# A change to a kernel

A Trainium2 kernel in raw Bass for eight cores. Each change is traced through the code before it is run; then its result is given, and at the end why.

## The inputs

From the reference program:

~~~python
D_MODEL = 1024
BATCH = 8
SEQ = 2048
DEPTH = 1
DEC_BATCH = 128
DEC_SEQ = 1
PAST_LEN = 16384
PAGE_SIZE = 128
POOL_WINDOWS = (2, 4, 8, 16)
N_POOL_GROUPS = len(POOL_WINDOWS)
POOL_WIDTH = D_MODEL // 2
POOL_GROUP = POOL_WIDTH // N_POOL_GROUPS
POOL_STATE = max(POOL_WINDOWS) - 1
GMLP_WIDTH = D_MODEL // 2
N_GMLP_GROUPS = 4
GMLP_GROUP = GMLP_WIDTH // N_GMLP_GROUPS
CHUNK = 128
D_FF = -(-8 * D_MODEL // (3 * 256)) * 256
IN_WIDTH = POOL_WIDTH + 2 * GMLP_WIDTH + 2 * D_MODEL
EPS = 1e-6
kernel_name = "pool_gmlp_gated_hybrid_step"
def setup_inputs(seed: int = 0) -> dict:
    key = jax.random.key(seed)
    ks = jax.random.split(key, 20)
    f32 = jnp.float32
    def nrm(k, shape, scale):
        return jax.random.normal(k, shape, f32) * scale
    def gain(k, shape):
        return 1.0 + 0.02 * jax.random.normal(k, shape, f32)
    return {
        "x_prompt": nrm(ks[0], (BATCH, SEQ, D_MODEL), 1.0),
        "x_sample": nrm(ks[1], (DEC_BATCH, DEC_SEQ, D_MODEL), 1.0),
        "state_pool": nrm(ks[2], (DEPTH, DEC_BATCH, POOL_STATE, POOL_WIDTH), 1.0),
        "w_in": nrm(ks[3], (DEPTH, D_MODEL, IN_WIDTH), D_MODEL ** -0.5),
        "g_mix": gain(ks[4], (DEPTH, D_MODEL)),
        "w_pool": nrm(ks[5], (DEPTH, N_POOL_GROUPS, POOL_GROUP, POOL_GROUP), POOL_GROUP ** -0.5),
        "s_pool": gain(ks[6], (DEPTH, POOL_WIDTH)),
        "w_s": nrm(ks[7], (DEPTH, N_GMLP_GROUPS, CHUNK, CHUNK), CHUNK ** -0.5),
        "b_s": gain(ks[8], (DEPTH, N_GMLP_GROUPS, CHUNK)),
        "g_v": gain(ks[9], (DEPTH, GMLP_WIDTH)),
        "w_pool_out": nrm(ks[10], (DEPTH, POOL_WIDTH, D_MODEL), POOL_WIDTH ** -0.5),
        "w_gmlp_out": nrm(ks[11], (DEPTH, GMLP_WIDTH, D_MODEL), GMLP_WIDTH ** -0.5),
        "w_out": nrm(ks[12], (DEPTH, D_MODEL, D_MODEL), D_MODEL ** -0.5),
        "g_ffn": gain(ks[13], (DEPTH, D_MODEL)),
        "w_gate": nrm(ks[14], (DEPTH, D_MODEL, D_FF), D_MODEL ** -0.5),
        "w_up": nrm(ks[15], (DEPTH, D_MODEL, D_FF), D_MODEL ** -0.5),
        "w_down": nrm(ks[16], (DEPTH, D_FF, D_MODEL), D_FF ** -0.5),
        "g_final": gain(ks[17], (D_MODEL,)),
    }
~~~

## The kernel

This version passes the check below. Parts that the changes do not touch are left out, as marked.

~~~python
import numpy as np
from contextlib import ExitStack
import concourse.bass as bass
import concourse.mybir as mybir
from concourse.bass_utils import run_bass_kernel_spmd
F32 = mybir.dt.float32
F16 = mybir.dt.float16
AF = mybir.ActivationFunctionType
ALU = mybir.AluOpType
D = 1024
DFF = 2816
NF = DFF // 128
SEQ = 2048
NSMP = 16
NCORES = 8
NT = SEQ // 128
TOK = SEQ + NSMP
EPS = 1e-6
XW = 1032
NBANK = 8
ENGS = ('sp', 'pool', 'act', 'dve', 'pe')
NFA = 10
HTOK = TOK // 2
NJ = 3
WJ = HTOK // NJ
NXS = 6
GRAN = 16
LAG = 3000.0
HSL = 1000.0
ENTER = 650.0
LAND = 750.0
C_ID = 0
C_GT = 128
C_BS = 136
C_SM = C_BS + 512
C_IC = C_SM
C_SP = C_IC + 64
C_W00 = C_SP + 4
C_B0 = C_W00 + 4
C_GVT = C_B0 + 4
C_MASK = C_GVT + 4
C_WS = C_MASK + 128
C_STB = C_WS + 512
C_WP = C_STB + 1024
C_SEL = C_WP + 512
C_GV = C_SEL + 128
C_GF = C_GV + 512
C_GN = C_GF + 1024
C_ALL = C_GN + 1024
def unit_list():
    u = []
# ... lines 52 to 55 left out
    for d in range(8):
        if d % 2 == 0:
            u.append(('go', d // 2))
        u += [('ga', d), ('gb', d)]
    u += [('wo', k) for k in range(8)]
    for f in range(NF):
        u += [('wg', f), ('wu', f), ('wd', f)]
    return u
UNITS = unit_list()
UIDX = {u: i for i, u in enumerate(UNITS)}
class PT:
    def __init__(self):
        self.bank = None
        self.ops = []
        self.lw = None
        self.rd = []
class PV:
    def __init__(self, pt, fn):
        self.pt = pt
        self.fn = fn
# ... lines 76 to 78 left out
class Rings:
    def __init__(self):
        self.t = 0.0
        self.q = [[], []]
        self.gate = [0.0, 0.0]
        self.pend = []
    def left(self, i):
        return sum(x[0] * x[1] for x in self.q[i])
    def enter(self, o):
        i = 1 if o.eng == 'pool' else 0
        if not self.q[i]:
            self.gate[i] = self.t + (LAG if self.q[1 - i] else 0.0)
        self.q[i].append([o.nbytes[0], o.nbytes[1], o])
    def add(self, t, o):
        self.pend.append((t, o.i, o))
        self.pend.sort()
    def step(self, limit):
        while True:
            while self.pend and self.pend[0][0] <= self.t:
                self.enter(self.pend.pop(0)[2])
# ... lines 99 to 136 left out
class Prog:
    def __init__(self, PS):
        self.PS = PS
        self.ops = []
        self.lw = {}
        self.rd = {}
        self.gc = {}
        self.untracked = set()
    def r(self, x):
        return x.fn(self.PS[x.pt.bank]) if isinstance(x, PV) else x
# ... lines 147 to 158 left out
        base = int(ap.offset) % dims[0][0]
# ... lines 160 to 167 left out
    def add(self, eng, fn, reads=(), writes=(), dur=100.0, lat=100.0, prio=0.0, dma=None, nbytes=0,
# ... lines 169 to 171 left out
        o.eng, o.fn, o.dur, o.lat, o.prio, o.dma, o.nbytes = eng, fn, dur, lat, prio, dma, nbytes
# ... lines 173 to 220 left out
        return o
    def schedule(self, bank_free0):
        ops = self.ops
        for o in ops:
# ... lines 225 to 239 left out
        def est(o, ready):
            t = max(free[o.eng], ready)
            if o.alloc:
                fb = [bank_free[b] for b in range(NBANK) if bank_pt[b] is None]
                if len(fb) < len(o.alloc):
                    return None
                t = max(t, sorted(fb)[len(o.alloc) - 1])
            return t
        nleft = len(ops)
        def release(o):
            for s in o.succs:
                q = ops[s]
                q.npred -= 1
                if q.npred == 0:
                    rd = 0.0
                    for p in q.preds:
                        if q.eng == 'pe' and ops[p].eng == 'pe':
                            rd = max(rd, ops[p].end)
                        else:
                            rd = max(rd, ops[p].done)
                    cand[q.eng].append((rd + q.margin, s))
# ... lines 261 to 376 left out
    def run(self, eng, e, sems):
        for o in self.order[eng]:
            for (sk, val) in o.waits:
                e.wait_ge(sems[sk], val)
            ins = o.fn(e)
            if o.dma is not None:
                ins.then_inc(sems[o.dma], 16)
            else:
                ins.then_inc(sems['E_' + eng], 1)
def nfree(ap):
    n = 1
    for (_, c) in list(ap.ap)[1:]:
        n *= int(c)
    return n
def build_nc():
    nc = bass.Bass("TRN2", target_bir_lowering=False, dynamic_dma_scratch_size=4096)
    def din(name, shape):
        return nc.dram_tensor(name, list(shape), F32, kind="ExternalInput").ap()
    def dout(name, shape):
        return nc.dram_tensor(name, list(shape), F32, kind="ExternalOutput").ap()
# ... lines 397 to 406 left out
    xd = nc.dram_tensor("xd", [SEQ, D], F32, kind="Internal").ap()
    st3 = st.rearrange("(b k) c -> b k c", k=15)
    es = ExitStack()
    with es:
        def sb(name, shape, dt):
            return es.enter_context(nc.sbuf_tensor(name, list(shape), dt))
# ... lines 413 to 417 left out
        X = sb("X", [128, NXS + 1, XW], F32)
        Fr = sb("Fr", [128, 4472], F32)
# ... lines 420 to 422 left out
        NCOL = 72
# ... lines 424 to 433 left out
        gT = idg[:, 128:136]
# ... lines 435 to 453 left out
        def mt(n):
            a = Mr[:, mo[0]:mo[0] + n]
            mo[0] += n
            return a
# ... lines 458 to 464 left out
        bs_repf = mt(256).bitcast(F16)
        bs_rep = bs_repf.rearrange("p (g i) -> p g i", g=4)
        wsb = mt(528)
        bs_row = wsb[:, 0:512]
        ones = nout[:, 384:512]
        AB = mt(1088).rearrange("p (a t) -> p a t", a=2)
# ... lines 471 to 473 left out
        mgo = M16[:, 17408:17408 + 4096].rearrange("p (g c) -> p g c", g=4)
# ... lines 475 to 478 left out
        hb = [Sx[:, 8 * HTOK + i * 1032:8 * HTOK + i * 1032 + 1024] for i in range(4)]
# ... lines 480 to 482 left out
        PS = [es.enter_context(nc.psum_tensor("ps%d" % i, [128, 512], F32)) for i in range(NBANK)]
        P = Prog(PS)
        P.untracked.add('junk')
        def mm(pt, sl, pairs, prio, start=True, stop=True, after=(), more=False):
            out = PV(pt, sl)
            n = nfree(pairs[0][1])
            rd = [x for pr in pairs for x in pr]
            def fn(e):
                ap = P.r(out)
                ins = None
                for i, (l, rr) in enumerate(pairs):
                    ins = e.matmul(out=ap, lhsT=l, rhs=rr, start=(start and i == 0),
                                   stop=(stop and i == len(pairs) - 1), skip_group_check=more)
                return ins
            f = 4.0 if pairs[0][1].dtype == F32 else 1.0
            per = max(25.0, n / 2.4 * f + 2.5)
            return P.add('pe', fn, reads=rd, writes=[out], dur=per * len(pairs), lat=140.0, prio=prio, after=after)
        def pe_multi(pt, items, prio, per, reads, nmm):
            out = PV(pt, lambda p: p[:, :])
            return P.add('pe', lambda e: items(e, PS[pt.bank]), reads=reads, writes=[out],
                         dur=per * nmm, lat=140.0, prio=prio)
        def act(out, in_, func, prio, scale=1.0, accum=None, n=None):
            reads = [in_] + ([scale] if not isinstance(scale, float) else [])
            writes = [out] + ([accum] if accum is not None else [])
            def fn(e):
                kw = {}
                if accum is not None:
                    kw['accum_out'] = accum
                return e.activation(out=P.r(out), in_=P.r(in_), func=func, scale=scale, **kw)
# ... lines 512 to 516 left out
        def vdur(n, per):
            return n * per + 65.0
        def vtt(out, a, b, op, prio, n, eng='dve', per=1.04, margin=0.0):
            return P.add(eng, lambda e: e.tensor_tensor(out=P.r(out), in0=P.r(a), in1=P.r(b), op=op),
                         reads=[a, b], writes=[out], dur=vdur(n, per), lat=145.0, prio=prio, margin=margin)
        def vhh(out, a, b, op, prio, n, margin=0.0):
            return vtt(out, a, b, op, prio, n, per=0.52, margin=margin)
        def vstt(out, a, sc, b, op0, op1, prio, n):
            rd = [a, b] + ([sc] if not isinstance(sc, float) else [])
            return P.add('dve', lambda e: e.scalar_tensor_tensor(out=P.r(out), in0=P.r(a), scalar=sc,
                                                                 in1=P.r(b), op0=op0, op1=op1),
                         reads=rd, writes=[out], dur=vdur(n, 1.04) + 65.0, lat=145.0, prio=prio)
        def vts(out, a, s1, s2, op0, op1, prio, n):
            rd = [a] + [s for s in (s1, s2) if s is not None and not isinstance(s, float)]
            return P.add('dve', lambda e: e.tensor_scalar(out=P.r(out), in0=P.r(a), scalar1=s1, scalar2=s2,
                                                          op0=op0, op1=op1),
                         reads=rd, writes=[out], dur=vdur(n, 0.6), lat=145.0, prio=prio)
        def vcopy(out, a, prio, n, eng='dve', per=0.6):
            return P.add(eng, lambda e: e.tensor_copy(out=P.r(out), in_=P.r(a)),
                         reads=[a], writes=[out], dur=vdur(n, per), lat=145.0, prio=prio)
        def memset(eng, ap, val, prio=-5.0):
            return P.add(eng, lambda e: e.memset(ap, val), writes=[ap], dur=vdur(nfree(ap), 1.04),
                         lat=145.0, prio=prio)
        def rows(n, b):
            return (max(1.0, n / 16.0), 45.0 + b * 0.04)
        def dma(q, out, in_, sem, nbytes, prio, after=(), tr=False):
            def fn(e):
                if tr:
                    return e.dma_start_transpose(out=out, in_=in_)
                return e.dma_start(out=out, in_=in_)
            return P.add(q, fn, reads=[in_], writes=[out],
                         dur=(570.0 if q == 'pool' else 450.0), lat=0.0, prio=prio, dma=sem, nbytes=nbytes,
                         after=after, margin=(300.0 if q == 'pool' else 0.0))
        where = {}
        def load(u, ap, sem, prio, after=()):
            where[u] = ap
            o_ = dma('pool', ap, wpk[UIDX[u], :, :], sem, rows(128, 4096), prio, after)
            o_.slack = HSL if prio < 0.35 else 0.0
            return o_
        def U(u):
            return where[u]
# ... lines 558 to 560 left out
        def xtile(t):
            return xt_of[t]
        x_dma = {}
        def xload(t, prio, after=()):
            s_ = xtile(t)
            if t < NT:
                o_ = dma('sp', slots[s_][:, 0:D], xp[t * 128:(t + 1) * 128, :], 'x%d' % s_, rows(128, 4096), prio, after)
            else:
                o_ = dma('sp', slots[s_][:NSMP, 0:D], xs[:, :], 'x%d' % s_, rows(16, 4096), prio, after)
            x_dma[t] = o_
        on = memset('dve', ones[0:1, :], 1.0, -9.0)
        xload(0, -10.0)
        dma('act', idg[:, :], cst[:, C_ID:C_ID + 136], 'c0', rows(128, 544), -9.9)
        dma('act', bs_row[0:1, :], cst[0:1, C_BS:C_BS + 512], 'c4', rows(1, 2048), -9.8)
        for t in range(1, NXS):
            xload(t, -10.0 + 0.1 * t)
        wd_ = {}
        for g in range(4):
            wd_[('a', g)] = load(('a', g), Sx[:, g * 1024:(g + 1) * 1024], 'w%d' % g, 0.1 + 0.01 * g)
        for k in range(4):
            wd_[('v', k)] = load(('v', k), Sx[:, 4 * HTOK + k * 1024:4 * HTOK + (k + 1) * 1024], 'w%d' % (4 + k),
                                 0.2 + 0.01 * k)
        for g in range(4):
            wd_[('u', g)] = load(('u', g), spare[:, g, :], 'w%d' % (8 + g), 0.3 + 0.01 * g)
        def cload(dst, c0, n, sem, prio, after, R=128):
            dma('sp', dst, cst[:R, c0:c0 + n], sem, rows(R, 4 * n), prio, after=[after])
        cload(cg, C_SM, 720, 'c3', -9.64, wd_[('a', 2)])
        cload(gv[:NSMP, :], C_GV, 512, 'c2', -9.61, wd_[('u', 2)], NSMP)
        cload(sgf, C_STB, 1664, 'c10', -1.2, wd_[('u', 3)])
        for g in range(4):
            wd_[('po', g)] = load(('po', g), mgo[:, g, :], 'w%d' % (12 + g), 0.4 + 0.01 * g, after=[wd_[('u', 1)]])
        zm = memset('dve', Pr[:, 0, 1408:2048], 0.0, -6.0)
        memset('dve', mhalf[:, :], -0.5)
# ... lines 594 to 597 left out
        vcopy(ident_b[:, :], ident_f, -5, 128)
        act(samT[0:1, 0:8], mhalf[0:1, 0:1].to_broadcast([1, 8]), AF.Square, -9.0, n=8)
        def spread(row, dst, n, prio, after=()):
            for c in range(0, n, 512):
                pt = PT()
                mm(pt, lambda p: p[:, :], [(ones[0:1, :], row[0:1, c:c + 512])], prio, after=after)
                vcopy(dst[:, c:c + 512], PV(pt, lambda p: p[:, :]), prio, 512, per=1.04)
        col = [0]
        def newcol():
            col[0] += 1
            return (col[0] % (NCOL // 4)) * 4
        def rstd(src, R, inv, prio):
            k = newcol()
            n = nfree(src)
            act(junk[:R, 0:n], src, AF.Square, prio, scale=inv, accum=ss[:R, k:k + 1], n=n)
            P.add('pool', lambda e: e.tensor_tensor(out=rs[:R, k:k + 1], in0=ss[:R, k:k + 1],
                                                    in1=mhalf[:R, 0:1], op=ALU.pow),
                  reads=[ss[:R, k:k + 1], mhalf[:R, :]], writes=[rs[:R, k:k + 1]],
                  dur=(560.0 if prio < 100.0 else 850.0), lat=(200.0 if prio < 100.0 else 300.0), prio=-6.0)
            return rs[:R, k:k + 1]
        hbn = [0]
        sca = lambda t: False
        def norm(t, grep, prio, xbar):
            R = 128 if t < NT else NSMP
            xt = slots[xtile(t)]
            r = rstd(xt[:R, 0:D + 1], R, 1.0 / 32.0, prio)
            hi = hbn[0] % len(hb)
            hbn[0] += 1
            if grep is None:
                if sca(t):
                    act(hb[hi][:R, :], xt[:R, 0:D], AF.Copy, prio, scale=r, n=D)
                else:
                    vts(hb[hi][:R, :], xt[:R, 0:D], r, None, ALU.mult, ALU.bypass, prio, D)
            elif grep.dtype == F16:
                act(hb[hi][:R, :], xt[:R, 0:D], AF.Copy, prio, scale=r, n=D)
                vhh(hb[hi][:R, :], hb[hi][:R, :], grep[:R, :], ALU.mult, prio, D)
            dst = hT[:, :, t * 128:t * 128 + R]
            if xbar:
                return dma('sp', dst, hb[hi][:R, :], 't%d' % hi, (64.0, 24.0) if R == 128 else (8.0, 24.0), prio, tr=True)
            pt = PT()
            def trf(e, ps):
                pb = ps[:, :].bitcast(F16).rearrange("p (k t) -> p k t", k=8)
                ins = None
                for kc in range(8):
                    ins = e.transpose(out=pb[:, kc, :R], in_=hb[hi][:R, kc * 128:(kc + 1) * 128],
                                      identity=ident_b[:R, :R])
                return ins
            pe_multi(pt, trf, prio, 57.0 if R == 128 else 25.0, [hb[hi][:R, :], ident_b[:R, :R]], 8)
            src = PV(pt, lambda p: p[:, :].bitcast(F16).rearrange("p (k t) -> p k t", k=8)[:, :, :R])
            if grep is None:
                return vtt(dst, src, gT.rearrange("p (k o) -> p k o", o=1).to_broadcast([128, 8, R]), ALU.mult, prio, 8 * R)
            return act(dst, src, AF.Copy, prio, n=8 * R)
        fv = [0]
        fu = [0]
        gelus = []
        sigs = []
        def table(func, done):
            o_ = act(tmp16[0:1, 0:8], mhalf[0:1, 0:1].to_broadcast([1, 8]), func, -8.0, n=8)
            o_.dur = 1400.0
            o_.preds = sorted(set(o_.preds) | set(q.i for q in done))
            return o_
        def follow(o_, pre):
            o_.preds = sorted(set(o_.preds) | {pre.i})
            return o_
        def a_stage(b, g, segs, prio):
            ai = g % 2
            for (c0, W) in segs:
                pt = PT()
                mm(pt, lambda p, W=W: p[:, :W],
                   [(U(('a', g))[:, k * 128:(k + 1) * 128], hT[:, k, c0:c0 + W]) for k in range(8)], prio)
                lo = 32 + c0 - b * 512
                act(AB[:, ai, lo:lo + W], PV(pt, lambda p, W=W: p[:, :W]), AF.Copy, prio)
        npp_pt = PT()
        def chain(b, g, prio):
            ai = g % 2
            w = 2 ** (g + 1)
            A = AB[:, ai, :]
            L = 512
            dst = pooled[:, g, b * L:(b + 1) * L]
            if g == 0:
                vtt(dst, A[:, 31:31 + L], A[:, 32:32 + L], ALU.subtract, prio, L)
                if b == 0:
                    P.add('dve', lambda e: e.memset(pooled[:, 0, 0:1], 0.0), writes=[pooled[:, 0, 0:1]],
                          dur=70.0, lat=145.0, prio=prio)
            else:
                n = L + w
                d0, d1 = A[:, 32 - w:32 + L], A[:, 32 - 2 * w:32 + L - w]
                W = wsb[:, 16 - w:16 + L]
                P.add('dve', lambda e: e.tensor_tensor_scan(out=W, data0=d0, data1=d1, initial=0.0,
                                                            op0=ALU.add, op1=ALU.subtract),
                      reads=[d0, d1], writes=[W], dur=vdur(n, 2.08), lat=145.0, prio=prio)
                vstt(dst, A[:, 32:32 + L], float(-w), wsb[:, 16:16 + L], ALU.mult, ALU.add, prio, L)
                if b == 0:
                    vtt(tmp16[:, :], wsb[:, 16:32], invcnt[:, g, :], ALU.mult, prio, 16)
                    vstt(pooled[:, g, 0:16], A[:, 32:48], float(-w), tmp16[:, :], ALU.mult, ALU.add, prio, 16)
            if b < 3:
                vcopy(halo[:, g, :], A[:, 16 + L:32 + L], prio, 16)
            else:
                def tr(e, ps):
                    return e.transpose(out=ps[:15, g * 128:(g + 1) * 128], in_=A[:, L + 17:L + 32],
                                       identity=ident_f)
                pe_multi(npp_pt, tr, prio, 230.0, [A[:, L + 17:L + 32], ident_f], 1)
        def chain_sample(g, prio):
            w = 2 ** (g + 1)
            pt = PT()
            mm(pt, lambda p: p[:, 0:NSMP],
               [(stb[:120, i, g * 128:(g + 1) * 128], sel[:120, i, g, :]) for i in range(2)], prio)
            vstt(pooled[:, g, SEQ:TOK], aTs[:, g, :], float(1 - w), PV(pt, lambda p: p[:, 0:NSMP]),
                 ALU.mult, ALU.add, prio, 16)
        def v_tile(t, prio):
            R = 128 if t < NT else NSMP
# ... lines 709 to 727 left out
        def u_sample(prio):
# ... lines 729 to 731 left out
            def um(e, p):
                ins = None
                for g in range(4):
                    for k in range(8):
                        ins = e.matmul(out=p[:, g * 16:(g + 1) * 16], lhsT=uw[g][:, k * 128:(k + 1) * 128], rhs=rh[k],
                                       start=(k == 0), stop=(k == 7))
                return ins
# ... lines 739 to 743 left out
            def trs(e, p):
                ins = None
                for g in range(4):
                    ins = e.transpose(out=p[:, :].bitcast(F16)[:, g * 16:(g + 1) * 16],
                                      in_=vtok[:NSMP, 8, g * 128:(g + 1) * 128], identity=ident_b[:NSMP, :NSMP])
                return ins
            pe_multi(ps, trs, prio, 60.0, [vtok[:NSMP, 8, :], ident_b[:NSMP, :NSMP]], 4)
            s4 = stmp.rearrange("p (g t) -> p g t", g=4)
            bc = lambda c: c.rearrange("p (g o) -> p g o", o=1).to_broadcast([128, 4, 16])
            vtt(s4, PV(ps, lambda p: p[:, :].bitcast(F16)[:, 0:64].rearrange("p (g t) -> p g t", g=4)), bc(w00rep),
                ALU.mult, prio, 64)
            vtt(s4, s4, bc(b0rep), ALU.add, prio, 64)
            vtt(sgT[:, :, SEQ:TOK], s4, fs.rearrange("p (g t) -> p g t", g=4), ALU.mult, prio, 64)
        def a_sample(prio):
            pt = PT()
            rh = [hT[:, k, SEQ:TOK] for k in range(8)]
            aw = [U(('a', g)) for g in range(4)]
            def am(e, p):
                ins = None
                for g in range(4):
                    for k in range(8):
                        ins = e.matmul(out=p[:, g * 16:(g + 1) * 16], lhsT=aw[g][:, k * 128:(k + 1) * 128], rhs=rh[k],
                                       start=(k == 0), stop=(k == 7))
                return ins
            pe_multi(pt, am, prio, 50.0, rh + aw, 32)
            act(aTs[:, :, :], PV(pt, lambda p: p[:, 0:64].rearrange("p (g t) -> p g t", g=4)), AF.Copy, prio, n=64)
        def u_stage(b, g, prio):
# ... lines 771 to 778 left out
            tl = [(4 * b + j) % 8 for j in range(4)]
            def spat(e, p):
                ins = None
                for j, tv in enumerate(tl):
                    ins = e.matmul(out=p[:, j * 128:(j + 1) * 128],
                                   lhsT=vtok[:, tv, g * 128:(g + 1) * 128], rhs=wsT[:, g, :],
                                   start=True, stop=True)
                return ins
            pe_multi(ps, spat, prio, 57.0, [vtok[:, tv, g * 128:(g + 1) * 128] for tv in tl] + [wsT[:, g, :]], 4)
            sv = PV(ps, lambda p: p[:, :].rearrange("p (j i) -> p j i", j=4))
            vstt(sv, sv, gvT[:, g:g + 1], bs_rep[:, g:g + 1, :].to_broadcast([128, 4, 128]), ALU.mult, ALU.add,
                 prio, 512)
            vtt(sgT[:, g, c0:c0 + W], Fb[:, fi, :W], PV(ps, lambda p: p[:, :]), ALU.mult, prio, 512)
        def xl(t):
            xload(t, -10.0 + 0.1 * t)
        for t in range(4):
            norm(t, None, -4.0 + 0.1 * t, False)
            xl(t + NXS)
        xl(NT)
        for g in range(4):
            vtt(wsT[:, g, :], ws_raw[:, g, :], mask, ALU.mult, 8.0, 128, margin=6000.0)
        spread(bs_row, bs_repf, 512, 21.0, [wd_[('a', 3)]])
        for b in range(4):
            base = 100.0 * b
            if b > 0:
                for t in range(4 * b, 4 * b + 4):
                    norm(t, None, base - 85.0 + 0.1 * (t % 4), False)
                    if t + NXS < NT:
                        xl(t + NXS)
            if b == 1:
                norm(NT, None, base + 15.0, False)
                for g in range(4):
                    vts(wpTb[:, g, :], wp_raw[:, g, :], spT[:, g:g + 1], None, ALU.mult, ALU.bypass, base + 50.0, 128)
                for g in range(4):
                    for h in range(2):
                        pt = PT()
                        mm(pt, lambda p: p[:, :], [(wpTb[:, g, :], U(('po', g))[:, h * 512:(h + 1) * 512])], base + 58.0)
                        act(Wp[:, g, h * 512:(h + 1) * 512], PV(pt, lambda p: p[:, :]), AF.Copy, base + 58.0,
                            scale=1.0 / 2 ** (g + 1))
                a_sample(base + 55.0)
            for g in range(4):
                ai = g % 2
                w = 2 ** (g + 1)
                if w < 16:
                    memset('dve', AB[:, ai, 32 - 2 * w:32 - w], 0.0, base + 9.0)
                vcopy(AB[:, ai, 32 - w:32], halo[:, g, 16 - w:16], base + 9.0, 16)
                segs = [[(0, 128), (128, 128), (256, 256)], [(512, 256), (768, 256)], [(1024, 512)], [(1536, 512)]][b]
                a_stage(b, g, segs, base + (10.0 if b < 3 else 20.0) + g)
# ... lines 827 to 829 left out
            if b == 3:
                act(nout[:15, :], PV(npp_pt, lambda p: p[:15, :]), AF.Copy, base + 40.0)
                dma('sp', npp[:, :], nout[:15, :], 'q1', rows(16, 2048), 900)
            if b == 2:
                pt = PT()
                def atr(e, p):
                    ins = None
                    for g in range(4):
                        ins = e.transpose(out=p[:NSMP, g * 128:(g + 1) * 128], in_=aTs[:, g, :],
                                          identity=ident_f)
                    return ins
                pe_multi(pt, atr, base + 28.0, 230.0, [aTs[:, :, :], ident_f], 4)
                act(nout[:NSMP, :], PV(pt, lambda p: p[:NSMP, :]), AF.Copy, base + 28.0)
                dma('sp', nps[:, 14, :], nout[:NSMP, :], 'q2', rows(16, 2048), 900)
            for t in range(4 * b, 4 * b + 4):
                v_tile(t, base + (20.0 if b < 3 else 10.0) + 0.1 * (t % 4))
# ... lines 846 to 851 left out
        def blk(j):
            return slice(WJ * j, WJ * (j + 1)), slice(HTOK + WJ * j, HTOK + WJ * (j + 1))
        def ssum(j, prio, margin=0.0):
            c1, c2 = blk(j)
            A11, A12, A21, A22 = hT[:, 0:4, c1], hT[:, 4:8, c1], hT[:, 0:4, c2], hT[:, 4:8, c2]
            S1, S2, S4 = [Sj[j][:, q, :, :] for q in range(3)]
            vhh(S1, A21, A22, ALU.add, prio, 4 * WJ, margin)
            vhh(S2, S1, A11, ALU.subtract, prio, 4 * WJ)
            vhh(A21, A11, A21, ALU.subtract, prio, 4 * WJ)
            vhh(S4, A12, S2, ALU.subtract, prio, 4 * WJ)
        def a_ops(j):
            c1, c2 = blk(j)
            return {'A11': [hT[:, k, c1] for k in range(4)], 'A12': [hT[:, k, c1] for k in range(4, 8)],
                    'A22': [hT[:, k, c2] for k in range(4, 8)], 'S1': [Sj[j][:, 0, k, :] for k in range(4)],
                    'S2': [Sj[j][:, 1, k, :] for k in range(4)], 'S3': [hT[:, k, c2] for k in range(4)],
                    'S4': [Sj[j][:, 2, k, :] for k in range(4)]}
        def ring_load(u0, u1, s, prio, after=(), tprio=None):
            load(u0, Rg[:, s, 0:1024], 'r%da' % s, prio, after)
            ld = load(u1, Rg[:, s, 1024:2048], 'r%db' % s, prio, after)
            r = Rg[:, s, :]
            B11, B21, B12, B22 = r[:, 0:512], r[:, 512:1024], r[:, 1024:1536], r[:, 1536:2048]
            T1, T2, T4 = r[:, 2048:2560], r[:, 2560:3072], r[:, 3072:3584]
            prio = tprio or prio
            vhh(T1, B12, B11, ALU.subtract, prio, 512, 3000.0)
            vhh(T2, B22, T1, ALU.subtract, prio, 512)
            vhh(B12, B22, B12, ALU.subtract, prio, 512)
            vhh(T4, B21, T2, ALU.subtract, prio, 512)
            sp = lambda a: [a[:, k * 128:(k + 1) * 128] for k in range(4)]
            return {'B11': sp(B11), 'B21': sp(B21), 'B22': sp(B22), 'T1': sp(T1), 'T2': sp(T2), 'T3': sp(B12), 'T4': sp(T4), 'ld': ld}
        tails = [[], []]
        def product(A, B, tm, sl, prio, hook):
            b1, b3, b4 = PT(), PT(), PT()
            v1, v3, v4 = PV(b1, sl), PV(b3, sl), PV(b4, sl)
            def pr(a, b):
                return [(x, y) if tm else (y, x) for x, y in zip(A[a], B[b])]
            p1 = mm(b1, sl, pr('A11', 'B11'), prio, after=tails[-2])
            hook('P1', v1)
            p5 = mm(b3, sl, pr('S1', 'T1'), prio, after=[p1])
            mm(b1, sl, pr('S2', 'T2'), prio - 0.3, start=False, more=True)
            hook('U2', v1)
            p2 = mm(b4, sl, pr('A12', 'B21'), prio, after=[p1])
            hook('C11', v4)
            mm(b1, sl, pr('S3', 'T3'), prio - 0.3, start=False, more=True)
            hook('U3', v1)
            hook('C22', v3)
            p4 = mm(b1, sl, pr('A22', 'T4'), prio - 0.3, start=False, more=True)
            hook('C21', v1)
            p3 = mm(b3, sl, pr('S4', 'B22'), prio - 0.2, start=False, more=True)
            hook('C12', v3)
            tails.append([p3, p4])
# ... lines 902 to 905 left out
        def gate_unit(d, j, B, pr):
            c1, c2 = blk(j)
            ub = un[0] % 2
            un[0] += 1
            t1, t2, t3 = tb[3 * ub:3 * ub + 3]
            h = hp[4 * ub:4 * ub + 4]
            def hook(w, v):
                if w == 'P1':
                    act(t1, v, AF.Copy, pr, n=WJ)
                elif w == 'U2':
                    act(t2, v, AF.Copy, pr, n=WJ)
                elif w == 'U3':
                    act(t3, v, AF.Copy, pr, n=WJ)
                elif w == 'C21':
                    sigs.append(follow(act(h[2], v, AF.Sigmoid, pr, n=WJ), sig0))
                else:
                    t, s = {'C11': (t1, h[0]), 'C12': (t2, h[1]), 'C22': (t3, h[3])}[w]
                    vtt(t, t, v, ALU.add, pr, WJ)
                    sigs.append(follow(act(s, t, AF.Sigmoid, pr, n=WJ), sig0))
            dep = product(a_ops(j), B, False, full, pr, hook)
            dl = d % 2
            for i, c in enumerate((c1, c2)):
                pP, pQ = PT(), PT()
                mm(pP, full, [(Wp[:, g, d * 128:(d + 1) * 128], pooled[:, g, c]) for g in range(4)], pr + 0.4, after=dep)
                vtt(h[2 * i], h[2 * i], PV(pP, full), ALU.mult, pr, WJ)
                mm(pQ, full, [(U(('go', d // 2))[:, k * 256 + dl * 128:k * 256 + dl * 128 + 128], sgT[:, k, c])
                              for k in range(4)], pr + 0.4, after=dep)
                vtt(h[2 * i + 1], h[2 * i + 1], PV(pQ, full), ALU.mult, pr, WJ)
                vhh(merged[:, d, c], h[2 * i], h[2 * i + 1], ALU.add, pr, WJ)
        Gl = []
        for g in range(4):
            Gl.append(load(('go', g), mgo[:, g, :], 'w%d' % (12 + g), 990.0 + g))
        Bd = {}
        for j in range(NJ):
            ssum(j, 995.0 + j)
        dma('sp', nps[:, 0:14, :], st3[:, 1:15, :], 'q0', rows(16, 28672), 999.0, after=[Gl[3]])
        for d in range(3):
            Bd[d] = ring_load(('ga', d), ('gb', d), d, 0.6 + 0.01 * d, [wd_[('po', 3)]], 996.0 + d)
        for j in range(NJ):
            for d in range(3):
                gate_unit(d, j, Bd[d], 1000.0 + 3 * j + d)
        for k in range(4):
            load(('wo', k), spare[:, k, :], 'w%d' % (8 + k), 1900.0 + k)
        load(('wo', 4), mgo[:, 0, :], 'w12', 1901.0)
        for d in range(3, 8):
            Bd[d] = ring_load(('ga', d), ('gb', d), d % 3, 1000.0 + 10 * d)
            for j in range(NJ):
                gate_unit(d, j, Bd[d], 1000.0 + 10 * d + j)
            if d % 2 == 1:
                wo7 = load(('wo', 4 + d // 2), mgo[:, d // 2, :], 'w%d' % (12 + d // 2), 1900.0 + d)
        ringn = [8]
        def ffn_load(f, prio):
            s = f % 3
            return ring_load(('wg', f), ('wu', f), s, prio)
        dma('pool', gffn, cst[:, C_GF:C_GF + 1024], 'c5', rows(128, 4096), 1900, after=[x_dma[NT - 1]])
        def sample_mm(steps, nst, rd, prio):
            pt = PT()
            def f(e, p):
                ins = None
                for dd in range(8):
                    ls = steps(dd)
                    for i, (l, r) in enumerate(ls):
                        ins = e.matmul(out=p[:, dd * 16:(dd + 1) * 16], lhsT=l, rhs=r,
                                       start=(i == 0), stop=(i == len(ls) - 1))
                return ins
            pe_multi(pt, f, prio, 40.0, rd, 8 * nst)
            return PV(pt, lambda p: p[:, 0:128])
        def sample_back(src, prio):
            for h in range(2):
                pt = PT()
                def f(e, p, h=h):
                    ins = None
                    for q in range(4):
                        dd = 4 * h + q
                        ins = e.transpose(out=p[:NSMP, q * 128:(q + 1) * 128], in_=src[:, dd * 16:(dd + 1) * 16],
                                          identity=ident_f)
                    return ins
                pe_multi(pt, f, prio, 230.0, [src, ident_f], 4)
                xv = X[:NSMP, NXS, h * 512:(h + 1) * 512]
                vtt(xv, xv, PV(pt, lambda p: p[:NSMP, :]), ALU.add, prio, 512)
        stored = {}
        wo_order = [0, 8, 1, 9, 2, 10, NT, 3, 11, 4, 12, 5, 13, 6, 14, 7, 15]
        for i, t in enumerate([0, 8, 1, 9, 2, 10]):
            xt_of[t] = i
        for i, t in enumerate([3, 11, 4, 12, 5, 13, 6, 14, 7, 15]):
            xt_of[t] = NXS + 1 + i
        def xstore(t, prio, o_):
            stored[t] = dma('sp', xd[t * 128:(t + 1) * 128, :], slots[xtile(t)][:, 0:D], 'x%d' % xtile(t), rows(128, 4096), prio,
                            after=[o_])
        for n_, t in enumerate(wo_order):
            pr = 2000.0 + 10.0 * n_
            if t < NT:
                xload(t, 1950.0 + n_, [wo7] if n_ > 6 else ())
                xv_ = slots[xtile(t)]
                if xtile(t) > NXS:
                    memset('dve', xv_[:, D:D + 1], 32.0 * EPS ** 0.5, pr)
                for h in range(2):
                    pt = PT()
                    pairs = [(merged[:, k, t * 128:(t + 1) * 128], U(('wo', k))[:, h * 512:(h + 1) * 512])
                             for k in range(8)]
                    if n_ < 4:
                        mm(pt, lambda p: p[:, :], pairs[:7], 2000.0 + n_, stop=False)
                        mm(pt, lambda p: p[:, :], pairs[7:], pr, start=False)
                    else:
                        mm(pt, lambda p: p[:, :], pairs, pr)
                    xv = xv_[:, h * 512:(h + 1) * 512]
                    vtt(xv, xv, PV(pt, lambda p: p[:, :]), ALU.add, pr, 512)
            else:
                wo_l = [U(('wo', k)) for k in range(8)]
                mg = [merged[:, k, SEQ:TOK] for k in range(8)]
                pv = sample_mm(lambda dd: [(wo_l[k][:, dd * 128:(dd + 1) * 128], mg[k]) for k in range(8)], 8,
                               wo_l + mg, pr)
                act(samT[:, :], pv, AF.Copy, pr, n=128)
                sample_back(samT[:, :], pr)
            tlast = norm(t, gffn, pr + 1.0, t < NT)
            if t < NT and 6 < n_ < 10:
                xstore(t, pr + 100.0, tlast)
        for n_, t in enumerate(wo_order):
            if 10 <= n_ < 12:
                xstore(t, 2200.0 + n_, tlast)
        sil0 = table(AF.Silu, sigs)
        def ffn_unit(row, j, B, pr):
# ... lines 1028 to 1032 left out
            def hook(w, v):
# ... lines 1034 to 1039 left out
                elif w == 'C11':
                    vtt(t1, t1, v, ALU.add, pr, WJ)
                    follow(act(h[0], t1, AF.Silu, pr, n=WJ), sil0)
                elif w == 'C22':
                    vtt(h[3], t3, v, ALU.add, pr, WJ)
                elif w == 'C21':
                    follow(act(h[2], v, AF.Silu, pr, n=WJ), sil0)
                    vhh(Pr[:, row, c2], h[2], h[3], ALU.mult, pr, WJ)
                else:
                    vtt(h[1], t2, v, ALU.add, pr, WJ)
                    vhh(Pr[:, row, c1], h[0], h[1], ALU.mult, pr, WJ)
            product(a_ops(j), B, False, full, pr, hook)
        def wd_load(nf, fr, prio, lds):
            hh = nf // 2
            T = [M16[:, nf * 1024 + q * hh * 512:nf * 1024 + (q + 1) * hh * 512].rearrange("p (i c) -> p i c", i=hh)
                 for q in range(3)]
            raw = [M16[:, r * 1024:(r + 1) * 1024] for r in range(nf)]
            B = {n: [] for n in ('B11', 'B21', 'B22', 'T1', 'T2', 'T3', 'T4')}
            for i in range(hh):
                after = [lds[min(i // 2, 2)]]
                load(('wd', fr[i]), raw[i], 'd%d' % i, prio + 0.01 * i, after)
                load(('wd', fr[i + hh]), raw[i + hh], 'd%d' % (i + hh), prio + 0.01 * i, after)
                B11, B12 = raw[i][:, 0:512], raw[i][:, 512:1024]
                B21, B22 = raw[i + hh][:, 0:512], raw[i + hh][:, 512:1024]
                T1, T2, T4 = [T[q][:, i, :] for q in range(3)]
                vhh(T1, B12, B11, ALU.subtract, prio + 0.5, 512, 6000.0)
                vhh(T2, B22, T1, ALU.subtract, prio + 0.5, 512, 6000.0)
                vhh(B12, B22, B12, ALU.subtract, prio + 0.5, 512)
                vhh(T4, B21, T2, ALU.subtract, prio + 0.5, 512, 6000.0)
                for n, a in (('B11', B11), ('B21', B21), ('B22', B22), ('T1', T1), ('T2', T2), ('T3', B12), ('T4', T4)):
                    B[n].append(a)
            return raw, B
        def down_sample(nf, raw, first, prio):
            hh = nf // 2
            sm, ng = sneg[:, 0, 0:hh, :], sneg[:, 1, 0:hh, :]
            a1, a2 = Pr[:, 0:hh, SEQ:TOK], Pr[:, hh:nf, SEQ:TOK]
            vhh(sm, a1, a2, ALU.add, prio, 96)
            vts(ng, a1, -1.0, None, ALU.mult, ALU.bypass, prio, 96)
            def steps(dd):
                c = slice(dd * 128, (dd + 1) * 128)
                if dd < 4:
                    return [(raw[r][:, c], Pr[:, r, SEQ:TOK]) for r in range(nf)]
                return [(raw[i + hh][:, c], sm[:, i, :]) for i in range(hh)] + [(raw[i][:, c], ng[:, i, :]) for i in range(hh)]
            pv = sample_mm(steps, nf, raw + [sm, ng, a1, a2], prio)
            if first:
                act(samT[:, :], pv, AF.Copy, prio, n=128)
            else:
                vtt(samT[:, :], samT[:, :], pv, ALU.add, prio, 128)
        keep = [[0, 8, 1, 9, 2, 10], []]
        freed = []
        def down_pair(nf, t, B, sbuf, prio, last, hold):
# ... lines 1091 to 1093 left out
            s1, s2, s4 = sbuf
            vhh(s1, A21, A22, ALU.add, prio - 5.0, hh * 128)
            vhh(s2, s1, A11, ALU.subtract, prio - 5.0, hh * 128)
            vhh(A21, A11, A21, ALU.subtract, prio - 5.0, hh * 128)
            vhh(s4, A12, s2, ALU.subtract, prio - 5.0, hh * 128)
            sp = lambda a: [a[:, i, :] for i in range(hh)]
            A = {'A11': sp(A11), 'A12': sp(A12), 'A22': sp(A22), 'S1': sp(s1), 'S2': sp(s2), 'S3': sp(A21), 'S4': sp(s4)}
            for tt in (t, t + 8):
                if tt in keep[0]:
                    keep[0].remove(tt)
                else:
                    s_ = xt_of[tt] = (NXS + 11 + tt // 8) if not last and t == 3 else freed.pop(0)
                    x_dma[tt] = dma('sp', slots[s_][:, 0:D], xd[tt * 128:(tt + 1) * 128, :], 'x%d' % s_, rows(128, 4096),
                                    prio - 6.0, after=[stored[tt]])
            xa, xb = slots[xt_of[t]], slots[xt_of[t + 8]]
            lo, hi = slice(0, 512), slice(512, 1024)
            dst = {'P1': xa[:, lo], 'U2': xa[:, hi], 'C11': xa[:, lo], 'U3': xb[:, hi], 'C22': xb[:, hi],
                   'C21': xb[:, lo], 'C12': xa[:, hi]}
            def hook(w, v):
                x_ = dst[w]
                o_ = vtt(x_, x_, v, ALU.add, prio, 512)
                if last and w in ('C22', 'C12') and t == pair_orders[1][-1]:
                    for q in late[2 * (w == 'C12'):]:
                        q.preds = sorted(set(q.preds + [o_.i]))
            product(A, B, True, lambda p: p[:, :], prio, hook)
            for tt in (t + 8, t):
                xv = slots[xt_of[tt]]
# ... lines 1121 to 1124 left out
                else:
                    stored[tt] = dma('sp', xd[tt * 128:(tt + 1) * 128, :], xv[:, 0:D], 'x%d' % xt_of[tt], rows(128, 4096), prio + 1.0)
                if not hold and xt_of[tt] <= NXS:
                    freed.append(xt_of[tt])
        late = []
        def final_norm(t, pr, split=False, two=False):
            R = 128 if t < NT else NSMP
            xv = slots[xtile(t)][:R, :]
            dstd = yp[t * 128:(t + 1) * 128, :] if t < NT else ys[:, :]
            if not split:
                r = rstd(xv[:, 0:D + 1], R, 1.0 / 32.0, pr)
                for h in range(2 if two else 1):
                    c = slice(512 * h, 512 * h + 512) if two else slice(0, D)
                    o_ = vstt(xv[:, c], xv[:, c], r, gfin[:R, c], ALU.mult, ALU.mult, pr, nfree(xv[:, c]))
                    if two:
                        late.append(o_)
                dma('sp', dstd, xv[:, 0:D], 'o%d' % xtile(t), rows(128, 4096), pr)
                return
            ks = [newcol(), newcol()]
            for h, c in enumerate((slice(0, 512), slice(512, D + 1))):
                n = c.stop - c.start
                act(junk[:R, 0:n], xv[:, c], AF.Square, pr, scale=1.0 / 32.0, accum=ss[:R, ks[h]:ks[h] + 1], n=n)
            k0, k1 = ks
            vtt(ss[:R, k1:k1 + 1], ss[:R, k0:k0 + 1], ss[:R, k1:k1 + 1], ALU.add, -6.0, 1)
            P.add('pool', lambda e: e.tensor_tensor(out=rs[:R, k1:k1 + 1], in0=ss[:R, k1:k1 + 1],
                                                    in1=mhalf[:R, 0:1], op=ALU.pow),
                  reads=[ss[:R, k1:k1 + 1], mhalf[:R, :]], writes=[rs[:R, k1:k1 + 1]],
                  dur=560.0, lat=150.0, prio=-6.0)
            for h in range(2):
                c = slice(512 * h, 512 * h + 512)
                vstt(xv[:, c], xv[:, c], rs[:R, k1:k1 + 1], gfin[:R, c], ALU.mult, ALU.mult, pr, 512)
                dma('sp' if h == 0 else 'act', dstd[:, c], xv[:, c], 'o%d' % (30 + 2 * (t // 8) + h), rows(128, 2048), pr)
        base = 3000.0
        groups = [(0, NFA), (NFA, NF - NFA)]
        pair_orders = [[0, 1, 2, 3, 4, 5, 6, 7], [7, 6, 5, 4, 3, 2, 1, 0]]
        for gi, (f0, nf) in enumerate(groups):
# ... lines 1161 to 1165 left out
            Bf = {}
            n_ = 0
            wd = None
            for part in parts:
                bm = part is parts[-1] or (gi == 0 and part is parts[0])
                seqn = [(f, j) for j in ((2, 1, 0) if gi == 1 else range(NJ)) for f in part] if bm else [(f, j) for f in part for j in range(NJ)]
                if bm:
                    for f in part:
                        Bf[f] = ffn_load(f, base + 3 * n_)
                for (f, j) in seqn:
                    if gi == 0 and n_ < 9 and f == part[0]:
                        ssum(j, 2990.0 + j, 3500.0)
                    if f not in Bf:
                        Bf[f] = ffn_load(f, base + n_)
                        if gi == 0 and f == 3:
                            for i_ in range(12, 17):
                                xstore(wo_order[i_], 2990.0 + i_, Bf[f]['ld'])
                    ffn_unit(row(f), j, Bf[f], base + n_)
                    n_ += 1
                    if n_ == (19 if gi == 0 else 16):
                        raw, B = wd_load(nf, fr, base + 40.0, [Bf[f_]['ld'] for f_ in ((4, 5, 6) if gi == 0 else (13, 14, 15))])
            base += 100.0
            hh = nf // 2
            if gi == 0:
                fa = M16[:, 17920:17920 + 1920].rearrange("p (q i c) -> p q i c", q=3, i=5)
                fb_ = Fr[:, 3440:3440 + 960].bitcast(F16).rearrange("p (q i c) -> p q i c", q=3, i=5)
                sbufs = [[b_[:, q, :, :] for q in range(3)] for b_ in (fa, fb_)]
            else:
                sbufs = [[hT[:, 0:6, c_:c_ + 128] for c_ in cs] for cs in ((2 * WJ, 2 * WJ + 128, HTOK + 2 * WJ), (WJ, WJ + 128, HTOK + WJ))]
                dma('sp', gfin, cst[:, C_GN:C_GN + 1024], 'c6', rows(128, 4096), base - 60.0)
            if last:
                keep[0] = keep[1]
            for n_, t in enumerate(pair_orders[gi]):
                down_pair(nf, t, B, sbufs[n_ % 2], base + 10.0 * n_, last, gi == 0 and n_ >= 5)
                if n_ == 5:
                    down_sample(nf, raw, not last, base + 10.0 * n_ + 5.0)
                    if last:
                        sample_back(samT[:, :], base + 10.0 * n_ + 6.0)
                        final_norm(NT, base + 10.0 * n_ + 7.0)
            base += 100.0
        P.schedule([0.0] * 7 + [50000.0])
        z = Pr[:, 0, 1408:2048]
        pe = []
        t_ = 2000.0
        warm = []
        for o_ in P.order['pe']:
            if o_.start < 45000.0:
                gap = o_.start - t_
                n_ = int((gap - 700.0) / (430.0 if t_ < 6000.0 else 235.0)) if gap > 700.0 else 0
                if n_ > 0:
                    w_ = Op()
                    w_.loose = False
                    w_.i = len(P.ops)
                    P.ops.append(w_)
                    def wf(e, n_=n_):
                        ins = None
                        for _ in range(n_):
                            ins = e.matmul(out=PS[7][:, :], lhsT=z[:, 512:640], rhs=z[:, 0:512], start=True, stop=True)
                        return ins
                    w_.eng, w_.fn, w_.preds, w_.alloc, w_.dma = 'pe', wf, [zm.i], [], None
                    w_.start, w_.done, w_.pts = t_, t_, []
                    warm.append((o_, w_))
                    pe.append(w_)
            pe.append(o_)
            t_ = o_.end
        P.order['pe'] = pe
        before = {o_.i: w_ for (o_, w_) in warm}
        gl = []
        for o_ in P.glob:
            if o_.i in before:
                gl.append(before[o_.i])
            gl.append(o_)
        P.glob = gl
        P.resolve()
        keys = ['E_' + e for e in ('pool', 'act', 'dve', 'pe')] + sorted(P.cnt.keys())
        sems = {}
        for key in keys:
            sems[key] = es.enter_context(nc.semaphore(key))
        with nc.Block() as block:
            @block.sync
            def _(e):
                P.run('sp', e, sems)
                for key in sorted(P.cnt):
                    if key[0] in 'oq':
                        e.wait_ge(sems[key], P.cnt[key])
            @block.gpsimd
            def _(e):
                P.run('pool', e, sems)
            @block.scalar
            def _(e):
                P.run('act', e, sems)
            @block.vector
            def _(e):
                P.run('dve', e, sems)
            @block.tensor
            def _(e):
                P.run('pe', e, sems)
    build_nc.prog = P
    return nc
def _tables():
# ... lines 1266 to 1269 left out
    for g in range(4):
        w = 2 ** (g + 1)
        for t in range(16):
            invcnt[:, g, t] = w / min(w, t + 1)
        for bl in range(8):
            for k in range(15):
# ... lines 1276 to 1279 left out
def _pack(w_in, w_po, w_go, w_out, w_gate, w_up, w_down):
    wpk = np.empty((len(UNITS), 128, 1024), dtype=np.float32)
    wi = w_in.reshape(8, 128, 3584)
    kcol = lambda w, c0: w[:, :, c0:c0 + 128].transpose(1, 0, 2).reshape(128, 1024)
# ... lines 1284 to 1309 left out
_NC_CACHE = {}
# ... lines 1311 to 1325 left out
    base = np.zeros((128, C_ALL), dtype=np.float32)
# ... lines 1327 to 1360 left out
~~~

## The check

Each version is built for the chip and then run in the instruction-level simulator with its race detector on. The run must end, and the outputs must be finite and agree with the reference within bounds. A version can fail by a data race, a semaphore race, a deadlock, NaN or inf, wrong values, a read of memory that it has not written, or a refusal by the build. The simulator fills memory that was never written with NaN and refuses most reads of bytes that still belong to an earlier tile.

## Change 1, to the kernel above

~~~diff
--- before.py
+++ after.py
@@ -27,6 +27,9 @@
 GRAN = 16
 LAG = 3000.0
 HSL = 1000.0
+BK7 = 22000.0
+WDM = 10000.0
+XB = 12
 ENTER = 650.0
 LAND = 750.0
 C_ID = 0
@@ -621,7 +624,7 @@
             R = 128 if t < NT else NSMP
             xt = slots[xtile(t)]
             r = rstd(xt[:R, 0:D + 1], R, 1.0 / 32.0, prio)
-            hi = hbn[0] % len(hb)
+            hi = hbn[0] % (len(hb) if grep is None else 4)
             hbn[0] += 1
             if grep is None:
                 if sca(t):
@@ -633,7 +636,10 @@
                 vhh(hb[hi][:R, :], hb[hi][:R, :], grep[:R, :], ALU.mult, prio, D)
             dst = hT[:, :, t * 128:t * 128 + R]
             if xbar:
-                return dma('sp', dst, hb[hi][:R, :], 't%d' % hi, (64.0, 24.0) if R == 128 else (8.0, 24.0), prio, tr=True)
+                o_ = dma('sp', dst, hb[hi][:R, :], 't%d' % hi, (64.0, 24.0) if R == 128 else (8.0, 24.0), prio, tr=True)
+                if grep is None:
+                    vtt(dst, dst, gT.rearrange("p (k o) -> p k o", o=1).to_broadcast([128, 8, R]), ALU.mult, prio, 8 * R)
+                return o_
             pt = PT()
             def trf(e, ps):
                 pb = ps[:, :].bitcast(F16).rearrange("p (k t) -> p k t", k=8)
@@ -797,12 +803,12 @@
         xl(NT)
         for g in range(4):
             vtt(wsT[:, g, :], ws_raw[:, g, :], mask, ALU.mult, 8.0, 128, margin=6000.0)
-        spread(bs_row, bs_repf, 512, 21.0, [wd_[('a', 3)]])
+        spread(bs_row, bs_repf, 512, -8.0)
         for b in range(4):
             base = 100.0 * b
             if b > 0:
                 for t in range(4 * b, 4 * b + 4):
-                    norm(t, None, base - 85.0 + 0.1 * (t % 4), False)
+                    nlast = norm(t, None, base - (85.0 if t < XB else 160.0) + 0.1 * (t % 4), t >= XB)
                     if t + NXS < NT:
                         xl(t + NXS)
             if b == 1:
@@ -947,12 +953,13 @@
         for k in range(4):
             load(('wo', k), spare[:, k, :], 'w%d' % (8 + k), 1900.0 + k)
         load(('wo', 4), mgo[:, 0, :], 'w12', 1901.0)
+        wo7 = load(('wo', 7), Fr[:, 3952:3952 + 512].bitcast(F16), 'w15', 1903.5)
         for d in range(3, 8):
             Bd[d] = ring_load(('ga', d), ('gb', d), d % 3, 1000.0 + 10 * d)
             for j in range(NJ):
                 gate_unit(d, j, Bd[d], 1000.0 + 10 * d + j)
-            if d % 2 == 1:
-                wo7 = load(('wo', 4 + d // 2), mgo[:, d // 2, :], 'w%d' % (12 + d // 2), 1900.0 + d)
+            if d in (3, 5):
+                load(('wo', 4 + d // 2), mgo[:, d // 2, :], 'w%d' % (12 + d // 2), 1900.0 + d)
         ringn = [8]
         def ffn_load(f, prio):
             s = f % 3
@@ -995,7 +1002,7 @@
         for n_, t in enumerate(wo_order):
             pr = 2000.0 + 10.0 * n_
             if t < NT:
-                xload(t, 1950.0 + n_, [wo7] if n_ > 6 else ())
+                xload(t, 1950.0 + n_, [wo7] if n_ > 6 else [nlast])
                 xv_ = slots[xtile(t)]
                 if xtile(t) > NXS:
                     memset('dve', xv_[:, D:D + 1], 32.0 * EPS ** 0.5, pr)
@@ -1003,7 +1010,7 @@
                     pt = PT()
                     pairs = [(merged[:, k, t * 128:(t + 1) * 128], U(('wo', k))[:, h * 512:(h + 1) * 512])
                              for k in range(8)]
-                    if n_ < 4:
+                    if n_ < 0:
                         mm(pt, lambda p: p[:, :], pairs[:7], 2000.0 + n_, stop=False)
                         mm(pt, lambda p: p[:, :], pairs[7:], pr, start=False)
                     else:
@@ -1062,10 +1069,10 @@
                 B11, B12 = raw[i][:, 0:512], raw[i][:, 512:1024]
                 B21, B22 = raw[i + hh][:, 0:512], raw[i + hh][:, 512:1024]
                 T1, T2, T4 = [T[q][:, i, :] for q in range(3)]
-                vhh(T1, B12, B11, ALU.subtract, prio + 0.5, 512, 6000.0)
-                vhh(T2, B22, T1, ALU.subtract, prio + 0.5, 512, 6000.0)
+                vhh(T1, B12, B11, ALU.subtract, prio + 0.5, 512, WDM)
+                vhh(T2, B22, T1, ALU.subtract, prio + 0.5, 512, WDM)
                 vhh(B12, B22, B12, ALU.subtract, prio + 0.5, 512)
-                vhh(T4, B21, T2, ALU.subtract, prio + 0.5, 512, 6000.0)
+                vhh(T4, B21, T2, ALU.subtract, prio + 0.5, 512, WDM)
                 for n, a in (('B11', B11), ('B21', B21), ('B22', B22), ('T1', T1), ('T2', T2), ('T3', B12), ('T4', T4)):
                     B[n].append(a)
             return raw, B
@@ -1203,13 +1210,13 @@
                         sample_back(samT[:, :], base + 10.0 * n_ + 6.0)
                         final_norm(NT, base + 10.0 * n_ + 7.0)
             base += 100.0
-        P.schedule([0.0] * 7 + [50000.0])
+        P.schedule([0.0] * 7 + [BK7])
         z = Pr[:, 0, 1408:2048]
         pe = []
         t_ = 2000.0
         warm = []
         for o_ in P.order['pe']:
-            if o_.start < 45000.0:
+            if o_.start < min(BK7 - 1000.0, 45000.0):
                 gap = o_.start - t_
                 n_ = int((gap - 700.0) / (430.0 if t_ < 6000.0 else 235.0)) if gap > 700.0 else 0
                 if n_ > 0:
~~~

### Trace

1. The diff, hunk by hunk.
- Constants BK7 = 22000, WDM = 10000, XB = 12.
- `norm`: the `hb` index is modulo `len(hb)` in the mixing norm, and modulo 4 in the FFN norm.
- `norm`, xbar branch: with `grep is None`, a DVE multiply by `gT` runs in place on `hT` after the DMA transpose; the transpose op is returned.
- `spread(bs_row, ...)`: prio -8, no `after`.
- Tiles 12..15 in b = 3 use the transpose path; `nlast` holds the last norm.
- `wo7` moves from `mgo[:, 3, :]` to `Fr[:, 3952:4464]`, still on 'w15', and is added before the d = 3..7 loop.
- That loop now loads wo5 and wo6 only.
- The first x reloads come after `nlast`.
- The 7+1 split of the wo matmul is disabled (`n_ < 0`).
- The margins in `wd_load` become WDM.
- Bank 7 is free from 22000; warm matmuls stop at 21000.

2. Buffer index. With four entries, both modulos are 4. The norm sequence is tiles 0..3, 4..7, NT, 8..11, 12..15, so tile 12 has hbn = 13 and hi = 1; tiles 13, 14, 15 get 2, 3, 0. The first FFN norm has hbn = 17 and hi = 1. Lines after the `hb` definition are left out, so its length may be larger, but every index stays within the list.

3. Is 't1' reused while a transpose is in flight? The FFN norm writes `hb[1]` through `act`, and, with four entries, tile 12's transpose reads `hb[1]`; `dma` declares `reads=[in_]`. That write therefore depends on the transpose, and the new transpose depends on the write. The two increments of 't1' are chained through the buffer.

4. Is the transpose legal? The source is fp16 on 128 rows, the destination is `hT[:, :, t*128:t*128+128]` in SBUF, and the queue is 'sp'. The Trainium skill's DMA page asks for a 2-byte dtype, SBUF as target, HWDGE and a 32-byte aligned address. Column 1536 is byte 3072, a multiple of 32. All transposes are on 'sp', so there is no second transposing stream. The added `vtt(dst, dst, gT...)` declares `dst` as read and written, so it waits for the transpose, and the projections that read `hT` wait for it. Returning `o_` instead of the multiply affects only `nlast`, an ordering hint for reloads. The operands are SBUF fp16 and a broadcast fp32, with the same `gT` view as the PSUM form had.

5. `spread` early. It reads `ones[0:1, :]` (the memset at -9.0) and `bs_row[0:1, :]` (DMA 'c4'); both writers come before it in program order and are declared reads. `wsb` is rewritten later by `chain`, which comes after it in program order. Dropping `after` removes only a time hint.

6. Bank 7. A warm block is inserted before an op with `o_.start < 21000`. A real user of bank 7 is estimated at 22000 or later by `t = max(t, sorted(fb)[...])`. All warm blocks precede it on PE, whose matmuls complete in program order, and a reader waits for the later real matmul. `z` is zeroed by `zm`, named in `preds`. The warm window only shrinks.

7. Does anything overwrite wo7 in `Fr` before use? The load is now added before the gate units of d = 3..7. Those use `tb[3*ub:3*ub+3]` and `hp[4*ub:4*ub+4]`. Six fp32 tiles of 344 take 2064 words and eight fp16 tiles take 1376, together 3440. If these views lie at the start of `Fr`, they end below 3952; their definitions are left out. The range 3952+512 = 4464 is inside 4472. `fb_` covers 3440..4400, but is written in the down phase, after the wo matmuls in program order. The shape 512 fp32 as 1024 fp16 matches a unit.

8. The semaphore of wo7. `load(('po', g), mgo[:, g, :], 'w%d' % (12 + g))` takes 'w15' to 16. `load(('go', g), mgo[:, g, :], 'w%d' % (12 + g))` takes it to 32, and wo7 to 48. Before, wo7 also wrote `mgo[:, 3, :]`, so it waited for the PE readers of go3, which had waited for 32. Now its target is `Fr`, with no byte in common with `mgo[:, 3, :]`.

9. Does another printed dependency restore that order? The call is `load(('wo', 7), Fr[...], 'w15', 1903.5)` with an empty `after`. go3 is read by gate units d = 6 and 7, which are added after wo7 and do not precede it. wo4 waits for go0's readers only. Both DMAs are issued from pool, yet the Trainium skill's DMA page says completion is not ordered by the issuing queue, and that two DMAs in flight on one semaphore can fill each other's count. PE's wait for go3 is `w15 >= 32`; starting from 16, go3's +16 and wo7's +16 can both reach it. Nothing printed orders wo7's increments after that wait or after go3's landing. `Prog.__init__` shows no last-DMA table per semaphore, though `add` and `resolve` are partly left out and could hold one.

10. Do other loads keep semaphore and buffer together? wo0..3 use `spare[:, k]` with w8+k, as u did; wo4..6 use `mgo[:, 0..2]` with w12..14; rings use r0a..r2b; x slots use 'x%d'. All match. Only wo7 departs from it.

11. Remaining places. The first seven reloads take `[nlast]`, an op object defined at b = 3, and no earlier op depends on them. The full eight-pair matmul has start on its first pair and stop on its last. WDM changes a scheduling margin only. wo5 on w13 and wo6 on w14 keep their slots.

12. Weighing. Transposes, bank 7, the spread and the matmul close. The one place without a closing line is 'w15', with go3 and wo7 in different buffers and unordered. On the printed lines, the forecast is that the race detector reports a semaphore race there. The doubt is an unprinted guard in `add` or `resolve`, with which the version would pass.

Verdict before the run: it fails with a semaphore race (chance of passing: 45 in 100).

### Result

The version failed with a semaphore race.

~~~text
SemaphoreRace: Pool (I-367) increments semaphore 156:w15 from 32 to 48 and is not ordered after SP (I-87)'s wait for it >= 32, which can be met by Pool (I-361) (incremented it to 32) and also by this update: on hardware the wait may pass after either.
~~~

## Trying a fix

Step 9 found it: Pool I-361 is go3's load, taking w15 to 32, and Pool I-367 is wo7's, 32 to 48. The waiter named is SP I-87, likely the `nps` copy with `after=[Gl[3]]`. wo7 needs its own semaphore; waiting for go3 would hold Pool.

~~~diff
--- before.py
+++ after.py
@@ -954,5 +954,5 @@
             load(('wo', k), spare[:, k, :], 'w%d' % (8 + k), 1900.0 + k)
         load(('wo', 4), mgo[:, 0, :], 'w12', 1901.0)
-        wo7 = load(('wo', 7), Fr[:, 3952:3952 + 512].bitcast(F16), 'w15', 1903.5)
+        wo7 = load(('wo', 7), Fr[:, 3952:3952 + 512].bitcast(F16), 'wo7', 1903.5)
         for d in range(3, 8):
             Bd[d] = ring_load(('ga', d), ('gb', d), d % 3, 1000.0 + 10 * d)
~~~

With `wo7` separate, w15 ends at 32 and no later increment can meet a wait for go3. Semaphores are built from `P.cnt`, so the new key gets one, counted from 16; w15 is number 156, which leaves room below 256 for one more. The remaining risk is a second fault hidden by the first, in the `Fr` range, the new transposes or a left-out rule for key names. Other printed loads keep slot and semaphore together, which weighs for a pass. Chance of passing: 85 in 100.

The patched version passed the check.

The pass confirms that a separate count removes the reported race. The patched version was not run on a chip. It cures the fault and gives up one further semaphore; wo7 stays in `Fr`, and no wait for go3 is added. "wo7 needs its own semaphore" is too strong, since ordering its load after go3's would also do. The first try named the SP waiter by a guess, marked "likely". No other printed place needs mending.

## Why change 1 failed

The deciding rule is that of semaphore waits for at least a count: an increment that the wait does not count, but by which it can also be met in place of one that it counts, must be ordered after the wait, or after the increments that it counts.

In the passing kernel wo7 wrote `mgo[:, 3, :]` and so followed go3's PE readers, which had waited for go3's 32. It was thus ordered after the counted increments, and that made it safe beside the SP wait too. The move to `Fr` removed this buffer dependency, and the empty `after` supplies none.

On a chip, the DMA page says two in-flight DMAs sharing a semaphore can fill each other's count. For the SP wait an early pass does not spoil the guarded copy itself, since that copy moves `st3` and never reads go3. Whether PE's own go3 wait could pass early with stale `mgo[:, 3, :]` is not run.

The trace in hindsight. The forecast was right. Step 9 decided it, with step 8's count of 16, 32, 48.

Step 9 puts the ambiguity at "PE's wait for go3"; the message names SP's. The printed `after=[Gl[3]]` on the `nps` copy was missed. Step 5's "removes only a time hint" and step 4's "an ordering hint" are false in the same way: `after=` adds a real dependency, and nothing else printed makes an SP op wait for w15 at 32. A PE race on the same count is neither shown nor excluded.

Step 11 is false: "The first seven reloads take `[nlast]`". Index 6 of `wo_order` is NT, which is not reloaded there, so n_ = 0..5 gives six.

Steps 2 and 7 leaned on left-out definitions, of `tb` and `hp` in step 7 and of whatever may extend `hb` in step 2. Step 9 left a guard in `add` or `resolve` open; the result settles that none ordered this pair. The patched version passing settles the other suspicions for the simulator, though no run tested those hunks alone.

To carry over. When a DMA load moves to another buffer or earlier in the program but keeps its semaphore, list every wait on that semaphore's earlier counts, including queues that wait only through `after=`, and find what orders the new increment after each wait or after the increments that the wait counts.
